# A change to a kernel

A Trainium2 kernel in raw Bass. Each change is traced through the code before it is run; then its result is given, and at the end why.

## The inputs

From the reference program:

~~~python
D_MODEL = 1024
BATCH = 1
SEQ = 512
DEPTH = 1
D_MIX = D_MODEL
D_ATTN = D_MIX // 2
D_LRU = D_MIX - D_ATTN
HEAD_DIM = 64
N_ATTN_HEADS = D_ATTN // HEAD_DIM
N_LRU_BLOCKS = 8
LRU_BLOCK = D_LRU // N_LRU_BLOCKS
CONV_WIDTH = 4
LRU_C = 8.0
Q_BLOCK = 128
N_GROUPS = 4
EXPERTS_PER_GROUP = 4
N_EXPERTS = N_GROUPS * EXPERTS_PER_GROUP
TOP_K_IN_GROUP = 2
D_EXPERT = D_MODEL // 2
LN_EPS = 1e-5
RMS_EPS = 1e-6
NEG_INF = -1e30
DEEPNORM_ALPHA = (2.0 * DEPTH) ** 0.25
DEEPNORM_BETA = (8.0 * DEPTH) ** -0.25
D_IN = 3 * D_ATTN + N_ATTN_HEADS + 2 * D_LRU
_first_inputs = first_inputs
_narrow_inputs = first_inputs
GRID_W = 64
CTX_LEN = 256
NA_HEADS = 8
NA_WIN_R = 8
NA_WIN_C = 16
GQA_HEADS = 8
GQA_KV_HEADS = 2
ROPE_THETA = 10000.0
N_EXPERTS_2 = 32
TOP_K = 4
D_FF = D_MODEL
SWIGLU_LIMIT = 7.0
SWIGLU_ALPHA = 1.702
EXPERT_BLOCK = 128
NORM_EPS = 1e-6
NA_WIDTH = NA_HEADS * HEAD_DIM
GQA_WIDTH = GQA_HEADS * HEAD_DIM
GQA_KV_WIDTH = GQA_KV_HEADS * HEAD_DIM
def setup_inputs(seed=0):
    out = dict(first_inputs(seed))
    for name, value in second_inputs(seed + 1).items():
        if name != "x":
            out[name + "_2"] = value
    return out
def setup_inputs(seed=0):
    import zlib
    import numpy as np
    out = dict(_drawn_inputs(seed))
    spreads = {}
    factors = {'ctx_2': 6.953,
     'c_ctx_2': 2.818,
     'b_mod_2': 8.0,
     'g_pre_mix_2': 8.0,
     'g_post_mix_2': 8.0,
     'g_pre_ffn_2': 8.0,
     'g_post_ffn_2': 28.038,
     'rpb_2': 51.382,
     'g_qnorm_2': 8.0,
     'g_knorm_2': 8.0,
     'b_router_2': 47.466,
     'b_gu_2': 43.319,
     'b_dn_2': 64.0}
    for name, (base, spread) in spreads.items():
        noise = np.random.default_rng([zlib.crc32(name.encode()), seed]).standard_normal(out[name].shape)
        drawn = base * np.exp(spread * noise) if base else spread * noise
        out[name] = __import__('jax').numpy.asarray(drawn.astype(out[name].dtype))
    for name, factor in factors.items():
        out[name] = (out[name] * factor).astype(out[name].dtype)
    return out
~~~

## The kernel

This version passes the check below. Parts that the changes do not touch are left out, as marked.

~~~python
from collections import namedtuple
from contextlib import ExitStack, contextmanager
import concourse.bass as bass
from concourse import mybir
F32 = mybir.dt.float32
F32R = mybir.dt.float32r
I32 = mybir.dt.int32
U32 = mybir.dt.uint32
ALU = mybir.AluOpType
ACT = mybir.ActivationFunctionType
AX = mybir.AxisListType
P = 128
D = 1024
KD = D // P
T = 512
# ... lines 16 to 24 left out
HI_SLOTS = 3
AHEAD = 2
CHUNK = 2048
ARENA = 24832
# ... lines 29 to 39 stand in the diff
        count[0] += 1
        ins.then_inc(sem, 1)
        eng.wait_ge(sem, count[0])
    return link
@contextmanager
def stage(nc):
    before = nc.snapshot_sems()
# ... lines 47 to 52 left out
def sems(nc, ctx, prefix, *names):
    return namedtuple("Semaphores", names)(*[nc.alloc_semaphore(name=f"{prefix}_{n}") for n in names])
# ... lines 55 to 57 left out
def stream_sems(nc, ctx, prefix, k, used=None, after=None, offset=0, more_hi=(), slots=SLOTS, split=1):
    s = Parts()
    s.hi_made = nc.alloc_semaphore(name=f"{prefix}_hi_made")
    s.lo_made = nc.alloc_semaphore(name=f"{prefix}_lo_made")
    s.chunk_used = used if used is not None else nc.alloc_semaphore(name=(f"{prefix}_chunk_used"))
    s.after, s.offset, s.ahead, s.ahead_landed = after, offset, 0, ()
# ... lines 64 to 66 left out
    s.landed = [nc.alloc_semaphore(name=(f"{prefix}_landed{i}")) for i in range(slots * split)]
# ... lines 68 to 70 left out
def load_chunk(sp, k, s, src, c, per=0, j=0):
# ... lines 72 to 74 left out
    dst = s.raw[c % slots]
    if len(src.shape) == 3:
        dst = dst.rearrange("p (a b) -> p a b", a=src.shape[1])
    sp.dma_start(dst, src).then_inc(s.landed[c % slots], 16)
def load_ahead(nc, k, block, name, srcs):
    if not srcs:
        return
    here = nc.alloc_semaphore(name=f"{name}_ahead")
    @block.sync
    def _(sp):
        for i, src in enumerate(srcs):
            sp.dma_start(k.ring[:, i, :].rearrange("p (a b) -> p a b", a=src.shape[1]), src).then_inc(here, 16)
        sp.wait_ge(here, 16 * len(srcs))
def landed(eng, s, c, per=0, j=0):
    slots = len(s.raw)
    if per == 0 and 0 <= c < s.ahead:
        if s.ahead_landed:
            eng.wait_ge(s.ahead_landed[c], 16)
# ... lines 93 to 95 left out
    eng.wait_ge(s.landed[c % slots], (per // slots) * 16 * j + 16 * (c // slots + 1))
def make_hi(act, k, s, c, per=0, j=0, whole=False):
    landed(act, s, c, per, j)
    if whole:
        act.wait_ge(s.hi_made, per * j + c)
        act.sem_inc(s.hi_made, 1)
# ... lines 102 to 105 left out
def make_lo(dve, k, s, c, per=0, j=0, whole=False):
    dve.wait_ge(s.hi_made, per * j + c + 1)
    if whole:
        dve.wait_ge(s.lo_made, per * j + c)
        dve.sem_inc(s.lo_made, 1)
        return
    dve.tensor_tensor(s.lo[c % len(s.lo)], s.raw[c % len(s.raw)], s.hi[c % len(s.hi)].bitcast(F32),
                      ALU.subtract).then_inc(s.lo_made, 1)
def chunk_halves(pe, k, s, c, width, per=0, j=0):
# ... lines 115 to 121 left out
    rows = [("conv_w", a["conv_w"].rearrange("o w (j p) -> (o w j) p", p=P)),
            ("conv_b", a["conv_b"].rearrange("o (j p) -> (o j) p", p=P)),
            ("b_rg", a["b_rg"].rearrange("o (j p) -> (o j) p", p=P)),
            ("b_ig", a["b_ig"].rearrange("o (j p) -> (o j) p", p=P)),
            ("lam", a["lru_lambda"].rearrange("o (j p) -> (o j) p", p=P)),
            ("g_lru", a["g_lru"].rearrange("o (j p) -> (o j) p", p=P)),
# ... lines 128 to 133 left out
    at = 0
# ... lines 135 to 139 left out
    at = COLUMNS[name][0] + j
# ... lines 141 to 144 left out
class Modulation:
    def __init__(self, nc, name, jobs, acc, pairs, slots, early):
        self.jobs, self.acc, self.pairs, self.slots = jobs, acc, pairs, slots
        self.s = sems(nc, None, name, "acc", "summed", "reduced", "chain", "put", "rows_turned", "rows_made")
        self.landed = [nc.alloc_semaphore(name=f"{name}_landed{i}") for i in range(len(slots))]
# ... lines 150 to 162 left out
        _, w, _, piece = self.jobs[c // KD][0:4]
        src = w[0, c % KD * P:(c % KD + 1) * P, piece * D:(piece + 1) * D]
        pool.dma_start(self.slots[slot], src).then_inc(self.landed[slot], 16)
    def accumulate(self, k, dve, u):
        for c in range(u * MOD_PER, min((u + 1) * MOD_PER, len(self.place))):
            i, kd = c // KD, c % KD
# ... lines 169 to 188 left out
    def put(self, k, dve, jobs):
        for i in jobs:
            _, _, block, piece, kind, target, gain, _ = self.jobs[i]
            at = block * NBIAS + piece * KD
            bias, total = k.bias_cols[:, at:at + KD], k.small[:, 96 + KD * (i % 2):96 + KD * (i % 2) + KD]
# ... lines 194 to 197 left out
            if kind == "plain":
                dve.tensor_tensor(target, total, bias, ALU.add).then_inc(self.s.put, 1)
# ... lines 200 to 210 left out
    def copy_rows(self, k, act):
        n = len(self.jobs)
        act.wait_ge(self.s.rows_turned, 1)
        act.activation(k.arena[0:n * KD, ROWS_AT:ROWS_AT + P], k.psum[0:n * KD, 6, 0:P], ACT.Copy).then_inc(self.s.rows_made, 1)
    def store_rows(self, k, sp):
        for i, job in enumerate(self.jobs):
            k.mod_stores += 1
            sp.dma_start(job[7].rearrange("o (k p) -> (o k) p", p=P),
                         k.arena[i * KD:(i + 1) * KD, ROWS_AT:ROWS_AT + P]).then_inc(k.mod_stored, 16)
ZEROS_AT = 24596
DECAY_AT = 3
def first_in(nc, k, a, xn, u, chunks, whole, ada, acc, later, held):
    rows, nrows = column_rows(a)
    outs = [(n, use, i) for n, ch in enumerate(chunks) for use in ch["uses"]
            for i in range(TT if use["kind"] == "T" else 2)]
    after = [sum(o[0] <= n for o in outs) for n in range(len(chunks))]
    at = k.small
# ... lines 228 to 238 left out
    with stage(nc) as ctx:
        s = sems(nc, ctx, "in1", "loaded", "made", "cols_turned", "copied", "sig", "done", "silu", "zero", "padded", "ready",
                 "root", "normed", "direct", "part", "acc", "summed", "reduced", "put", "turned", "whole", "u_hi", "u_lo",
                 "multiplied", "emptied", "chain", "chain_act", "lam", "lam_exp", "mod_ahead")
        x_landed = [nc.alloc_semaphore(name=f"in1_x{t}") for t in range(TT)]
        ada_landed = [nc.alloc_semaphore(name=f"in1_ada{c}") for c in range(2 * NQ)]
# ... lines 245 to 380 left out
        def _(act):
# ... lines 382 to 386 left out
            act.activation(k.silu[:], k.cols[:, COLUMNS["c1"][0]:COLUMNS["c1"][0] + 3 * KD], ACT.Sigmoid).then_inc(s.sig, 1)
# ... lines 388 to 415 left out
        def _(dve):
# ... lines 417 to 423 left out
            def accumulate(i, kd):
# ... lines 425 to 430 left out
                else:
                    dve.wait_ge(s.acc, 6 * i + kd - 2)
# ... lines 433 to 459 left out
            dve.wait_ge(s.sig, 1)
# ... lines 461 to 466 left out
            for t in range(TT):
                dve.tensor_scalar(xn[:, t, :], k.x[:, t, :], aggr[:, t, 0:1], rstd[:, t:t + 1],
                                  ALU.subtract, ALU.mult).then_inc(s.normed, 1)
# ... lines 470 to 494 left out
def normalise(nc, k, name, src, ntt, width, dst, centre, eps, gain=None, bias=None, store=None, gate=None):
    halves = width // 512
    with stage(nc) as ctx:
        s = sems(nc, ctx, name, "rows", "chain", "ready", "root", "done", "stored")
        at = k.small
# ... lines 500 to 569 left out
def column_chunk(w, first, width=256):
# ... lines 571 to 584 left out
def gates_and_lru(nc, k, a, u, z, rest, small, cumulate, xb, gb, xc, r, ig, gl, out, fixed, mod_rows, mod):
# ... lines 586 to 588 left out
    with stage(nc) as ctx:
# ... lines 590 to 633 left out
        def _(sp):
# ... lines 635 to 642 left out
            def load_mod(n):
                c, kd = mod_chunks[n]
# ... lines 645 to 713 left out
        def _(pe):
            def modulate(n):
                c, kd = mod_chunks[n]
# ... lines 717 to 809 left out
def attend(nc, k, name, spec, probs, turned, make, first=(), ahead=()):
# ... lines 811 to 823 left out
    at, m = {}, len(first)
# ... lines 825 to 836 left out
    logits = k.psum[:, 0:4, :].rearrange("p (b a) n -> p b (a n)", b=2)
    with stage(nc) as ctx:
# ... lines 839 to 949 left out
        def _(dve):
# ... lines 951 to 953 left out
            def find_max(u):
                h, t = u // TILES, u % TILES
                dve.wait_ge(s.scored, u + 1)
                if spec.bias is not None:
                    part, bias = spec.bias(logits[:, u % 2, :], h, t)
# ... lines 959 to 998 left out
def forgetting_attention(nc, k, a, q, kf, v, o, fixed, mod_rows, bias_rows, following, raw):
# ... lines 1000 to 1007 left out
    spec.splits, spec.bias, spec.late = False, None, {}
# ... lines 1009 to 1020 left out
        rows = slice(HD * (h % 2), HD * (h % 2) + HD)
        return o[rows, h // 2, :], None, rows
    spec.products, spec.mix, spec.out = products, mix, out
    def make(nc, ctx):
# ... lines 1025 to 1031 left out
        def sync(sp):
# ... lines 1033 to 1045 left out
            for b in range(4):
                row, half = (2, 2, 6, 6)[b], slice(512 * (b % 2), 512 * (b % 2) + 512)
# ... lines 1048 to 1086 left out
        def q_lo(eng, h):
            eng.wait_ge(s.q_hi, h + 1)
            dst, src = halves(h, 1)
            eng.tensor_tensor(dst, src, halves(h, 0)[0].bitcast(F32), ALU.subtract).then_inc(s.q_lo, 1)
        def key_hi(act, j):
            act.activation(k_hi[:, j, :], kf[:, j, :], ACT.Copy).then_inc(s.k_hi, 1)
        def key_lo(eng, j):
            eng.wait_ge(s.k_hi, j + 1)
            eng.tensor_tensor(k_lo[:, j, :], kf[:, j, :], k_hi[:, j, :].bitcast(F32), ALU.subtract).then_inc(s.k_lo, 1)
        def value_hi(act, i):
            act.activation(v_hi[:, 2 * i:2 * i + 2, :], v[:, 2 * i:2 * i + 2, :], ACT.Copy).then_inc(s.v_hi, 1)
        def value_lo(eng, i):
            eng.wait_ge(s.v_hi, i + 1)
            eng.tensor_tensor(v_lo[:, 2 * i:2 * i + 2, :], v[:, 2 * i:2 * i + 2, :],
                              v_hi[:, 2 * i:2 * i + 2, :].bitcast(F32), ALU.subtract).then_inc(s.v_lo, 1)
# ... lines 1102 to 1131 left out
def block_one_mixer(nc, k, a):
# ... lines 1133 to 1141 left out
    arena = k.arena
# ... lines 1143 to 1154 left out
    def put_f(dst, j0, offset=0, scale=1.0):
# ... lines 1156 to 1199 left out
    rows = [k.rows[:, 0, :]] + [k.ring[:, 4 + i // 2, D * (i % 2):D * (i % 2) + D] for i in range(4)]
# ... lines 1201 to 1203 left out
def wide(ap, axis, n):
    ap = ap.unsqueeze(axis)
    shape = list(ap.shape)
    shape[axis] = n
    return ap.broadcast_to(shape)
# ... lines 1209 to 1214 left out
def project_and_normalise(nc, k, name, first, mixed, weights, tmp, upper, lower, last, rows, routers, xn, u):
    W = sum(ws.shape[1] for ws, _ in routers)
    router, bias = router_weights(k, W), router_bias(k, W)
    at = k.small
# ... lines 1219 to 1223 left out
    two = lambda t: x_rows(k.psum[:, 2 * (t % 2):2 * (t % 2) + 2, :])
    x_rows = lambda ap: ap.rearrange("p a n -> p (a n)")
    with stage(nc) as ctx:
        s = sems(nc, ctx, name, "rows", "router", "last", "w_hi", "w_lo", "multiplied", "emptied", "chain", "squared1", "inverted1",
                 "rooted1", "mixed", "squared2", "inverted2", "rooted2", "done", "turned", "put", "scored", "stored", "m_hi", "m_lo", "b_squared", "b_summed",
                 "meant1", "meant2", "columns", "summed", "b_inverted", "b_rooted", "half", "part")
        block = ctx.enter_context(nc.Block())
        @block.sync
        def _(sp):
            if first:
                sp.dma_start(k.pair[0:4 * KD, 0, 0:P], first.columns[1]).then_inc(s.columns, 16)
            if last is not None:
                sp.dma_start(raw[3].rearrange("p (a b) -> p a b", a=last.shape[1]), last).then_inc(s.last, 16)
            for dst, src in rows:
                sp.dma_start(dst, src.partition_broadcast(P)).then_inc(s.rows, 16)
            c = 0
            for ws, bs in routers:
# ... lines 1241 to 1243 left out
                sp.dma_start(bias[:, c:c + n], bs.partition_broadcast(P)).then_inc(s.router, 16)
# ... lines 1245 to 1412 left out
        def _(dve):
# ... lines 1414 to 1480 left out
            if first:
                for kk in range(KD):
                    if kk % 2 == 0:
                        c = kk // 2
                        dve.wait_ge(s.w_hi, c + 1)
                        dve.tensor_tensor(lo[c], raw[c], hi[c].bitcast(F32), ALU.subtract).then_inc(s.w_lo, 1)
                    dve.wait_ge(s.m_hi, kk + 1)
                    dve.scalar_tensor_tensor(out=mixed[1][kk], in0=first.whole[kk], scalar=first.gain[kk],
                                             in1=mixed[0][kk].bitcast(F32), op0=ALU.mult, op1=ALU.subtract).then_inc(s.m_lo, 1)
# ... lines 1490 to 1498 left out
            for c in range(lower, 4):
                if c >= upper:
                    dve.wait_ge(s.w_hi, c - upper + 1)
                dve.tensor_tensor(lo[c], raw[c], hi[c].bitcast(F32), ALU.subtract).then_inc(s.w_lo, 1)
# ... lines 1503 to 1514 left out
def route(nc, k, name, experts, top, groups, m):
    E, G = experts, groups
    W = E + G
    R = k.route
    NI = R.max_items + 1
# ... lines 1520 to 1525 stand in the diff
        s = sems(nc, ctx, name, "chain", "gexp_in", "gexp", "wexp_in", "wexp", "chosen",
                 "ranked", "slots", "listed", "items", "logits", "weighed", "comb", "placed", "slot_hot", "con_landed",
                 "con_squared", "con_ready", "con_root", "con_scaled", "con_turned")
        con = m.context
        at = [0]
        def take(*shape):
            n = 1
            for x in shape:
                n *= x
            ap = k.arena[:, ROUTE_AT + at[0]:ROUTE_AT + at[0] + n]
            at[0] += n
            if len(shape) == 1:
                return ap
            letters = "abcd"[:len(shape)]
            return ap.rearrange(f"p ({' '.join(letters)}) -> p {' '.join(letters)}",
                                **{x: y for x, y in zip(letters, shape)})
        bias, logits = router_bias(k, W), take(TT, W)
        scores, cand = take(TT, E), take(TT, E)
# ... lines 1544 to 1546 left out
        counts, blocks, upto, start = take(E), take(E), take(E), take(E)
        pos, posf, cmp = take(TT, E), take(TT, top), take(NI, E)
        pos_i, slot_i, item_i, slot_f, item_f = (take(TT, top) for _ in range(5))
        place, dest, empty = take(TT, top), take(NI), take(NI)
        slot_hot, item_hot = take(TT * top, P), take(TT * top, columns)
        shares = [take(TT, E) for _ in range(top)]
        row, far = take(NI), take(NI)
        if G:
            g_cand, g_hot, g_best, g_shift, g_total = (
                take(TT, G), take(TT, G), take(TT), take(TT, G), take(TT))
        block = ctx.enter_context(nc.Block())
        @block.sync
        def _(sp):
            if con is not None:
                sp.dma_start(con.rows, con.src).then_inc(s.con_landed, 16)
            if biased:
                b_up, b_down = m.bias
# ... lines 1564 to 1575 stand in the diff
        @block.gpsimd
        def _(pool):
            pool.memset(k.arena[:, 0:D], 0.0)
            if biased:
                pool.wait_ge(s.weighed, 1)
                for r in range(top):
                    pool.tensor_tensor(shares[r], chosen[:, r], wide(R.weight[:, :, r], 2, E), ALU.mult).then_inc(s.comb, 1)
                for r in range(1, top):
                    pool.wait_ge(s.comb, top + r - 1)
                    pool.tensor_tensor(k.comb[:] if r == top - 1 else shares[0], shares[0], shares[r],
                                       ALU.add).then_inc(s.comb, 1)
            pool.wait_ge(s.placed, 1)
            for t in range(TT):
# ... lines 1589 to 1594 stand in the diff
            pe.matmul(k.psum[:, 1, 0:(TT + 1) * E], k.before[:], picked.rearrange("p t e -> p (t e)"), start=True, stop=False)
            for t in range(TT):
                ins = pe.matmul(k.psum[:, 1, (t + 1) * E:(TT + 1) * E], k.ones[:], wide(picked[:, t, :], 1, TT - t),
                                start=False, stop=t == TT - 1)
# ... lines 1599 to 1636 left out
        def _(dve):
# ... lines 1638 to 1650 left out
            dve.sem_inc(s.logits, 1)
            if G:
                glog = logits[:, :, 0:G]
                first_max(glog, G, g_best, g_cand, g_hot)
                dve.tensor_tensor(g_shift, glog, wide(g_best, 2, G), ALU.subtract).then_inc(s.gexp_in, 1)
                sel = wide(g_hot, 3, E // G)
# ... lines 1657 to 1677 left out
            dve.sem_inc(s.chosen, 1)
            dve.tensor_tensor(shifted, best, wide(best[:, :, 0], 2, top), ALU.subtract).then_inc(s.wexp_in, 1)
# ... lines 1680 to 1685 left out
            dve.sem_inc(s.weighed, 1)
# ... lines 1687 to 1703 left out
            dve.sem_inc(s.items, 1)
# ... lines 1705 to 1715 left out
            dve.sem_inc(s.placed, 1)
# ... lines 1717 to 1733 left out
            link(dve.scalar_tensor_tensor(out=row, in0=listed, scalar=-1.0, in1=empty, op0=ALU.add, op1=ALU.add))
            link(dve.scalar_tensor_tensor(out=far, in0=dest, scalar=float(SKIP), in1=row, op0=ALU.mult, op1=ALU.add))
            if biased:
                link(dve.tensor_copy(R.ids[:, 0:NI], far))
                link(dve.tensor_tensor(dest, dest, row, ALU.add))
# ... lines 1739 to 1744 left out
def chunks_ahead(m):
    return min(SLOTS * m.split, 2 * KD * m.width * m.split // CHUNK)
def up_chunks(m, e, part):
    w, first = part
    rows = w[bass.ds(e, 1)].rearrange(m.row_view, p=P)
    per = CHUNK // m.split // m.width
# ... lines 1751 to 1756 stand in the diff
    FK = m.width // P
    SPLIT = m.split
    KPC, KPD = CHUNK // SPLIT // m.width, CHUNK // SPLIT // D
    BANKS = m.width // 512
# ... lines 1761 to 1765 left out
    biased = m.bias is not None
    at = [0]
    def take(n, rounded=False, rows=P):
        at[0] += n
        return (k.arena_r if rounded else k.arena)[0:rows, at[0] - n:at[0]]
    def tiles(n, rounded=False):
        return take(n * P, rounded).rearrange("p (k n) -> p k n", k=n)
    xg = take(D)
    xw = [tiles(KD) for _ in range(2)] if WHOLE else None
    x_hi, x_lo = [tiles(KD, True) for _ in range(2)], [tiles(KD, True) for _ in range(2)]
    h = take(m.width)
    gate, sig, prod = (take(m.width) for _ in range(3))
    h_hi, h_lo = tiles(FK, True), tiles(FK, True)
# ... lines 1779 to 1791 stand in the diff
        return SPLIT * (n + 1) - 1
    def up_banks(half):
        return k.psum[:, UP + BANKS * half:UP + BANKS * (half + 1), :].rearrange("p b n -> p (b n)")
    def turned_banks(tile, n):
# ... lines 1796 to 1803 stand in the diff
        block = ctx.enter_context(nc.Block())
        PAIRS = (R.max_items - 1) // 2
        @block.sync
        def _(sp):
# ... lines 1808 to 1811 left out
            def down(e, c0, per, j):
                for q in range(nB):
                    src = m.down[bass.ds(e, 1), q * P * KPD:(q + 1) * P * KPD, :]
                    load_chunk(sp, k, ss, src.rearrange("a (k p) n -> p (a k) n", p=P), c0 + q, per, j)
            def expert(j):
                return sp.value_load(R.expert_i[0:1, bass.ds(j, 1)], min_val=0, max_val=m.experts - 1)
            n = sp.value_load(R.last[0:1, 0:1], min_val=0, max_val=R.max_items - 1) + 1
            e = expert(0)
            up(e, m.gate, 0, 0, 0)
            up(e, m.up, nA, 0, 0)
            if biased:
                for i, t in enumerate((3, 0, 1, 2)):
                    sp.wait_ge(s.y_made, i + 1)
                    sp.dma_start(m.y[t * P:(t + 1) * P, :], first_y[t]).then_inc(R.y_ready, 16)
            with sp.Fori(0, PAIRS) as i:
# ... lines 1827 to 1832 stand in the diff
                        up(e, m.up, nA, PER, j)
            down(expert(n - 1), -nB, PER, n)
            then.sync(sp, PER * n)
        @block.gpsimd
        def _(pool):
            n = pool.value_load(R.last[0:1, 0:1], min_val=0, max_val=R.max_items - 1) + 1
            def gather(j, first=False):
                if not first:
                    pool.wait_ge(s.gathered, 16 * j)
                pool.tensor_copy(idx, R.ids[:, bass.ds(j, 1)]).then_inc(s.idx, 1)
# ... lines 1843 to 1845 left out
                pool.sem_inc(s.settled, 1)
                pool.indirect_dma_start(xg, None, m.x, bass.IndirectOffsetOnAxis(ap=idx.bitcast(U32), axis=0),
                                        bounds_check=T - 1, oob_is_err=False).then_inc(s.gathered, 16)
            def scatter(j):
                pool.wait_ge(s.y_stored, 16 * j + 16)
                pool.tensor_copy(to_row, R.dest[:, bass.ds(j, 1)]).then_inc(s.to_row, 1)
                pool.wait_ge(s.to_row, j + 1)
                pool.wait_ge(s.y_put, j + 2)
                pool.sem_inc(s.settled, 1)
                rows, place = ysb.rearrange("p h n -> p (h n)"), bass.IndirectOffsetOnAxis(ap=to_row.bitcast(U32), axis=0)
                if biased:
                    pool.indirect_dma_start(m.y, place, rows, None, compute_op=ALU.add).then_inc(s.y_stored, 16)
# ... lines 1858 to 1874 stand in the diff
            pool.sem_inc(s.finished, 1)
        @block.tensor
        def _(pe):
            n = pe.value_load(R.last[0:1, 0:1], min_val=0, max_val=R.max_items - 1) + 1
            def turn_x(j, first=False):
                pe.wait_ge(s.gathered, 16 * j + 16)
                if not first:
                    pe.wait_ge(s.h_lo, j - 1)
# ... lines 1883 to 1887 left out
            def turn_h(j):
                pe.wait_ge(s.h_part, j + 1)
# ... lines 1890 to 1893 left out
                ins.then_inc(s.h_turned, 1)
            def up(p, half, c0, per, j, before=None):
                for i in range(KD // KPC):
                    c = c0 + i
                    if before is not None and i == HT_BEFORE:
# ... lines 1899 to 1908 stand in the diff
                            out = k.psum[:, UP + BANKS * half + b, :]
                            cols = slice(512 * b, 512 * b + 512)
                            if c in WHOLE:
                                raw = ss.raw[c % SLOTS].rearrange("p (a b) -> p a b", b=m.width)[:, kk, cols]
# ... lines 1913 to 1919 stand in the diff
                for q in range(nB):
                    w = chunk_halves(pe, k, ss, c0 + q, D, per, jj)
                    if q == 0:
                        pe.wait_ge(s.y_put, j + 1)
                    for kk in range(KPD):
                        kf = KPD * q + kk
                        for hf in range(2):
                            ins = split3(pe, k.psum[:, YB + hf, :], (h_hi[:, kf, :], h_lo[:, kf, :]),
                                         [x[:, kk, hf * 512:(hf + 1) * 512] for x in w],
                                         kf == 0, kf == FK - 1)
                    ins.then_inc(ss.chunk_used, 1)
            if biased:
                for t in range(TT):
# ... lines 1933 to 1939 stand in the diff
                        ins = pe.matmul(k.psum[:, 2 * t + hf, :], comb_t[rows], b_down[rows, 512 * hf:512 * hf + 512],
                                        start=True, stop=True)
                ins.then_inc(s.y_summed, 1)
            if biased:
                pe.wait_ge(s.y_made, 1)
            turn_x(0, True)
# ... lines 1946 to 1955 stand in the diff
                ins = pe.transpose(k.psum[:, TB + kk // 4, (kk % 4) * P:(kk % 4 + 1) * P],
                                   xg[:, kk * P:(kk + 1) * P], k.ident[:])
            ins.then_inc(s.x_turned, 1)
            up(0, 1, nA, 0, 0)
            with pe.Fori(0, PAIRS) as i:
                for p in (1, 2):
                    j = 2 * i + p
# ... lines 1963 to 1970 stand in the diff
                        pe.wait_ge(s.part_read, 2 * j)
                        up(p % 2, 1, nA, PER, j)
            turn_h(n - 1)
# ... lines 1974 to 1976 left out
        def _(act):
            n = act.value_load(R.last[0:1, 0:1], min_val=0, max_val=R.max_items - 1) + 1
# ... lines 1979 to 1987 left out
            def sigmoid(j, free=True):
                if m.swiglu:
                    act.wait_ge(s.part_read, 2 * j + 1)
                    if free:
                        act.wait_ge(s.scaled, j)
                    act.activation(sig, gate, ACT.Sigmoid, scale=1.702).then_inc(s.sig, 1)
                else:
                    if free:
                        act.wait_ge(s.part_read, 2 * j)
                    act.activation(sig, up_banks(0), ACT.Sigmoid).then_inc(s.sig, 1)
            def read_h(j):
# ... lines 1999 to 2004 stand in the diff
                               ACT.Copy, scale=R.share[:, bass.ds(j, 1)] if biased else 1.0).then_inc(s.y_put, 1)
            if biased:
                act.wait_ge(s.comb_turned, 1)
                for t in range(TT):
                    act.activation(comb_t[32 * t:32 * t + m.experts], k.psum[0:m.experts, YB, t * P:(t + 1) * P],
                                   ACT.Copy).then_inc(s.comb_read, 1)
            make_hi(act, k, ss, 0)
            if biased:
                act.wait_ge(s.y_summed, 1)
                for t in (3, 0, 1, 2):
                    act.activation(first_y[t], k.psum[:, 2 * t:2 * t + 2, :].rearrange("p b n -> p (b n)"),
                                   ACT.Copy).then_inc(s.y_made, 1)
            make_hi(act, k, ss, 1)
            read_x(0, 0, False)
            for c in range(nA + nC):
                if c >= 2:
                    make_hi(act, k, ss, c, whole=c in WHOLE)
                if c == nA - 1:
                    read_x(1, 1)
                if c == nA + after(1):
# ... lines 2025 to 2030 stand in the diff
                    with act.If(j < n):
                        for l in range(PER):
                            c = l - nB
# ... lines 2034 to 2043 stand in the diff
            make = [make_hi(act, k, ss, -nB + q, PER, n) for q in range(min(nB, HI_SLOTS * SPLIT))]
            read_h(n - 1)
            for q in range(len(make), nB):
                make_hi(act, k, ss, -nB + q, PER, n)
            act.wait_ge(ss.chunk_used, PER * n + FIRST)
            put_y(n - 1)
            then.scalar(act)
# ... lines 2051 to 2059 stand in the diff
                    dve.wait_ge(s.x_whole, j + 1)
                part, banks = turned_banks(x_lo[p], KD)
                dve.tensor_tensor(part, banks, turned_banks(x_hi[p], KD)[0].bitcast(F32), ALU.subtract).then_inc(s.x_lo, 1)
            def lo_h(j):
                dve.wait_ge(s.h_hi, j + 1)
                part, banks = turned_banks(h_lo, FK)
                dve.tensor_tensor(part, banks, turned_banks(h_hi, FK)[0].bitcast(F32), ALU.subtract).then_inc(s.h_lo, 1)
            def clip_gate(j, used):
                dve.wait_ge(ss.chunk_used, used + FIRST)
                dve.tensor_scalar(gate, up_banks(0), 7.0, None, ALU.min).then_inc(s.part_read, 1)
            def glu_gate(j):
                dve.wait_ge(s.sig, j + 1)
                dve.tensor_tensor(gate, gate, sig, ALU.mult).then_inc(s.scaled, 1)
            def glu_up(j, used):
                dve.wait_ge(ss.chunk_used, used + FIRST)
                dve.tensor_scalar(prod, up_banks(1), 7.0, -7.0, ALU.min, ALU.max).then_inc(s.part_read, 1)
                dve.wait_ge(s.part_read, 2 * j + 2)
                dve.wait_ge(s.scaled, j + 1)
                dve.scalar_tensor_tensor(out=h, in0=prod, scalar=1.0, in1=gate, op0=ALU.add,
                                         op1=ALU.mult).then_inc(s.h_part, 1)
            def silu_gate(j):
                dve.wait_ge(s.sig, j + 1)
                dve.tensor_tensor(prod, up_banks(0), sig, ALU.mult).then_inc(s.part_read, 1)
            def silu_up(j, used):
                dve.wait_ge(ss.chunk_used, used + FIRST)
                dve.wait_ge(s.part_read, 2 * j + 1)
                dve.tensor_tensor(h, prod, up_banks(1), ALU.mult).then_inc(s.part_read, 1)
                dve.wait_ge(s.part_read, 2 * j + 2)
# ... lines 2088 to 2104 stand in the diff
                if c >= 1:
                    make_lo(dve, k, ss, c, whole=c in WHOLE)
                if c == nA - 1:
# ... lines 2108 to 2116 left out
            if biased:
                dve.wait_ge(R.y_ready, 16 * TT)
            with dve.Fori(0, PAIRS) as i:
                for p in (1, 2):
                    j = 2 * i + p
                    with dve.If(j < n):
                        for l in range(PER):
# ... lines 2124 to 2133 left out
                                clip_gate(j, PER * j - nB + nA)
                            if l == nA + after(2):
                                if m.swiglu:
# ... lines 2137 to 2144 stand in the diff
            else:
                silu_up(n - 1, PER * n - nB)
            make_lo(dve, k, ss, -nB, PER, n)
# ... lines 2148 to 2151 left out
def combine_and_normalise(nc, k, a, y, gate_dram, xn, ahead, con, finished, chunk_used, offset):
    R = k.route
    got = k.arena[:, 4096:4096 + 2 * TT * D].rearrange("p (m d) -> p m d", d=D)
    gate, gain, bias = k.rows[:, 0, :], k.rows[:, 1, :], k.pair.rearrange("p a n -> p (a n)")
    at = k.small
# ... lines 2157 to 2161 left out
    landed_y = [nc.alloc_semaphore(name=f"cx_y{i}") for i in range(2 * TT)]
    c = sems(nc, None, "ck", "multiplied", "emptied")
    landed_w = [nc.alloc_semaphore(name=f"ck_w{i}") for i in range(len(con.chunks))]
# ... lines 2165 to 2168 left out
        for i, (_, kind) in enumerate(con.chunks):
# ... lines 2170 to 2182 left out
    def sync(sp, chunks):
# ... lines 2184 to 2186 left out
        sp.dma_start(gate, gate_dram[0].partition_broadcast(P)).then_inc(s.gate, 16)
        sp.dma_start(gain, a["ln2_g"][0].partition_broadcast(P)).then_inc(s.affine, 16)
        sp.dma_start(bias, a["ln2_b"][0].partition_broadcast(P)).then_inc(s.affine, 16)
        sp.wait_ge(chunk_used, chunks + offset)
        for i, (src, _) in enumerate(con.chunks):
            if i == 2:
                sp.wait_ge(finished, 1)
# ... lines 2194 to 2198 left out
        for i, src in enumerate(ahead):
            sp.dma_start(k.ring[:, i, :].rearrange("p (a b) -> p a b", a=src.shape[1]), src).then_inc(s.weights, 16)
# ... lines 2201 to 2293 left out
    then = Parts()
    then.sync, then.tensor, then.scalar, then.vector = sync, tensor, scalar, vector
    return then
def combine_and_store(nc, k, y, gain_dram, gate_dram, out, finished, *rest):
    R = k.route
# ... lines 2299 to 2303 left out
    landed_y = [nc.alloc_semaphore(name=f"cs_y{i}") for i in range(TT)]
    HALF = D // 2
    def sync(sp, chunks):
        sp.dma_start(gain, gain_dram.partition_broadcast(P)).then_inc(s.rows, 16)
        sp.dma_start(gate, gate_dram.partition_broadcast(P)).then_inc(s.rows, 16)
        sp.wait_ge(finished, 1)
# ... lines 2310 to 2355 left out
    then = Parts()
    then.sync, then.tensor, then.scalar, then.vector = sync, lambda pe: None, scalar, vector
# ... lines 2358 to 2361 left out
    c.rows = k.arena[:, 16384:16384 + TC * D].rearrange("p (t d) -> p t d", t=TC)
# ... lines 2363 to 2412 left out
    at = k.ring[:, 4:6, :].rearrange("p a n -> p (a n)")
# ... lines 2414 to 2417 left out
    rows = flat.rearrange("p (m c) -> p m c", c=48)
# ... lines 2419 to 2423 left out
    half = NH * GRID_H // 2
# ... lines 2425 to 2459 left out
def second_in(nc, k, a, xn, u, chunks, qb, kb, tables, ahead):
    outs = []
    for n, ch in enumerate(chunks):
        ch["width"] = 256
        for use in ch["uses"]:
            count = use["tokens"] // P if use["kind"] == "T" else 2
            outs += [(n, use, i) for i in range(count)]
    after = [sum(o[0] <= n for o in outs) for n in range(len(chunks))]
# ... lines 2468 to 2478 left out
    with stage(nc) as ctx:
        s = sems(nc, ctx, "in2", "multiplied", "emptied", "turned", "whole", "u_hi", "u_lo", "rot_loaded", "q_mean", "q_root",
                 "k_mean", "k_root", "rotated", "bias_loaded", "chain", "chain_act")
        stored = [nc.alloc_semaphore(name=f"in2_stored{i}") for i in range(4)]
# ... lines 2483 to 2486 left out
        def _(sp):
            for n, ch in enumerate(chunks):
                if n == 4:
                    for t, name in zip(tables, ("cos_table", "sin_table")):
                        sp.dma_start(t, a[name].rearrange("(t p) a f -> p t a f", p=P)).then_inc(s.rot_loaded, 16)
                    sp.dma_start(g_q, a["g_qnorm_2"][0].partition_broadcast(P)).then_inc(s.rot_loaded, 16)
                    sp.dma_start(g_k, a["g_knorm_2"][0].partition_broadcast(P)).then_inc(s.rot_loaded, 16)
# ... lines 2494 to 2645 left out
def neighbour_attention(nc, k, a, qa, ka, va, oat):
# ... lines 2647 to 2666 left out
        for at, c0, c1 in pieces:
# ... lines 2668 to 2671 left out
    def bias(logits, h, t):
# ... lines 2673 to 2684 left out
        rows = slice(HD * (h % 2), HD * (h % 2) + HD)
        return oat[0][rows, h // 2, :], oat[1][rows, h // 2, :], rows
    spec.products, spec.bias, spec.mix, spec.out = products, bias, mix, out
# ... lines 2688 to 2773 left out
    spec.bias = None
    def asked(h):
        dst, rows = queries[:, h % 2, :], slice(HD, P)
# ... lines 2777 to 2789 left out
        rows = slice(HD * (h % 2), HD * (h % 2) + HD)
# ... lines 2791 to 2921 left out
    def use_f(dst, j0, first, uu, tokens, scale=1.0):
# ... lines 2923 to 2967 left out
    rows = [k.arena[:, 20480 + D * i:20480 + D * (i + 1)] for i in range(4)]
# ... lines 2969 to 2985 left out
        def sb(name, shape, dtype=F32):
# ... lines 2987 to 2994 left out
        k.ident, k.ones, k.before, k.causal = (sb(n, [P, P]) for n in ("ident", "ones", "before", "causal"))
        k.neg_sel = sb("neg_sel", [P, NH, P])
        k.iota, k.token, k.half_row = sb("iota", [P, P]), sb("token", [P, TT]), sb("half_row", [64, 1])
        k.rows = sb("rows", [P, 2, D])
# ... lines 2999 to 3008 left out
        k.arena, k.arena_r = sb_twice("arena", [P, ARENA])
        k.psum = ctx.enter_context(nc.psum_tensor("psum_all", [P, 8, 512], F32))
        k.route = Parts()
        k.route.expert_i, k.route.expert_f = sb("expert_i", [P, 48], I32), sb("expert_f", [P, 48])
# ... lines 3013 to 3049 left out
~~~

## The check

Each version is built for the chip and then run in the instruction-level simulator with its race detector on. The run must end, and the outputs must be finite and agree with the reference within bounds. A version can fail by a data race, a semaphore race, a deadlock, NaN or inf, wrong values, a read of memory that it has not written, or a refusal by the build. The simulator fills memory that was never written with NaN and refuses most reads of bytes that still belong to an earlier tile.

## Change 1, to the kernel above

~~~diff
--- before.py
+++ after.py
@@ -29,11 +29,12 @@
 ROWS_AT = 24700
 ROUTE_AT = 8192
 SKIP = 4096
+BIAS_AT = 22528
 CONTEXT_BANKS = (4, 5, 6, 0)
-def split3(eng, out, a, b, start, stop):
-    eng.matmul(out, a[0], b[0], start=start, stop=False)
-    eng.matmul(out, a[0], b[1], start=False, stop=False)
-    return eng.matmul(out, a[1], b[0], start=False, stop=stop)
+def split3(eng, out, a, b, start, stop, seeded=False):
+    eng.matmul(out, a[0], b[0], start=start, stop=False, skip_group_check=seeded)
+    eng.matmul(out, a[0], b[1], start=False, stop=False, skip_group_check=seeded)
+    return eng.matmul(out, a[1], b[0], start=False, stop=stop, skip_group_check=seeded)
 def chain(eng, sem):
     count = [0]
     def link(ins):
@@ -1520,6 +1521,7 @@
     R.ahead_landed = [nc.alloc_semaphore(name=f"{name}_ahead{i}") for i in range(chunks_ahead(m))]
     R.y_ready = nc.alloc_semaphore(name=f"{name}_y_ready")
     R.bias_landed = nc.alloc_semaphore(name=f"{name}_bias_landed")
+    R.row_landed = [nc.alloc_semaphore(name=f"{name}_row_landed{i}") for i in range(2)]
     biased = m.bias is not None
     columns = 2 * NI if biased else NI
     with stage(nc) as ctx:
@@ -1564,12 +1566,13 @@
                 for t in range(TT):
                     sp.dma_start(k.pair[32 * t:32 * t + m.experts].rearrange("p a d -> p (a d)"), b_down
                                  ).then_inc(R.bias_landed, 16)
-                sp.wait_ge(s.logits, 1)
-                for half in range(2):
-                    sp.dma_start(k.rows[32 * half:32 * half + m.experts].rearrange("p a d -> p (a d)"), b_up
-                                 ).then_inc(R.bias_landed, 16)
             sp.wait_ge(s.items, 1)
             e = sp.value_load(R.expert_i[0:1, 0:1], min_val=0, max_val=E - 1)
+            if biased:
+                sp.wait_ge(s.logits, 1)
+                for i in range(2):
+                    row = e if i == 0 else sp.value_load(R.expert_i[0:1, 1:2], min_val=0, max_val=E - 1)
+                    sp.dma_start(bias_row(k, i), b_up[bass.ds(row, 1)]).then_inc(R.row_landed[i], 16)
             raw = pieces([k.ring[:, i, :] for i in range(SLOTS)], m.split)
             for c, src in enumerate(first_chunks(m, e)):
                 sp.dma_start(raw[c].rearrange("p (a b) -> p a b", a=src.shape[1]), src).then_inc(R.ahead_landed[c], 16)
@@ -1589,6 +1592,9 @@
                 for r in range(top):
                     pool.tensor_scalar(slot_hot[:, t * top + r, :], k.iota[:], slot_f[:, t, r:r + 1], None,
                                        ALU.is_equal).then_inc(s.slot_hot, 1)
+            if biased:
+                pool.wait_ge(R.row_landed[0], 16)
+                pool.partition_broadcast(bias_wide(k), bias_row(k, 0))
         @block.tensor
         def _(pe):
             pe.wait_ge(s.chosen, 1)
@@ -1751,6 +1757,10 @@
     return [rows[:, i * per:(i + 1) * per, first:first + m.width] for i in range(KD // per)]
 def first_chunks(m, e):
     return (up_chunks(m, e, m.gate) + up_chunks(m, e, m.up))[0:chunks_ahead(m)]
+def bias_row(k, parity):
+    return k.rows[32 * parity:32 * parity + 1].rearrange("p a d -> p (a d)")
+def bias_wide(k):
+    return k.arena[:, BIAS_AT:BIAS_AT + 2 * D]
 Experts = namedtuple("Experts", "width experts top gate up down row_view bias down_bias swiglu whole x y context split")
 def experts(nc, k, name, m, ending):
     R = k.route
@@ -1779,13 +1789,11 @@
     ysb = take(D).rearrange("p (h n) -> p h n", h=2)
     idx, to_row = take(1).bitcast(I32), take(1).bitcast(I32)
     if biased:
-        bias_hl = take(m.bias[0].shape[1], True)
-        bias_raw = k.rows[0:64].rearrange("p a d -> p (a d)")
-        sel_up = [take(P, True) for _ in range(2)]
+        seeds = [bias_wide(k)[:, half * m.width:(half + 1) * m.width] for half in range(2)]
         b_down, comb_t = k.pair.rearrange("p a d -> p (a d)"), take(P)
         first_y = [prod, h, take(D), take(D)]
     more_hi = [take(CHUNK, True) for _ in range(SLOTS - HI_SLOTS)]
-    assert at[0] <= ARENA
+    assert at[0] <= (BIAS_AT if biased else ARENA)
     FIRST = SLOTS * SPLIT
     UP, YB, TB = 0, 4, 6
     def after(n):
@@ -1796,8 +1804,8 @@
         return tile.rearrange("p k n -> p (k n)"), k.psum[:, TB:TB + n // 4, :].rearrange("p b n -> p (b n)")
     with stage(nc) as ctx:
         s = sems(nc, ctx, name, "idx", "to_row", "settled", "gathered", "x_turned", "x_whole", "x_hi", "x_lo", "part_read",
-                 "scaled", "line_done", "sig", "h_part", "h_turned", "h_hi", "h_lo", "y_put", "y_stored", "bias_hi",
-                 "bias_lo", "bias_zero", "sel_up", "comb_turned", "comb_read", "y_summed", "y_made", "finished")
+                 "scaled", "line_done", "sig", "h_part", "h_turned", "h_hi", "h_lo", "y_put", "y_stored", "bias_wide",
+                 "seeded", "comb_turned", "comb_read", "y_summed", "y_made", "finished")
         ss = stream_sems(nc, ctx, name, k, offset=FIRST, more_hi=more_hi, split=SPLIT)
         ss.ahead, ss.ahead_landed = chunks_ahead(m), R.ahead_landed
         then = ending(nc, s.finished, ss.chunk_used, FIRST)
@@ -1827,6 +1835,10 @@
                 for p in (1, 2):
                     j = 2 * i + p
                     with sp.If(j < n):
+                        if biased:
+                            sp.wait_ge(s.bias_wide, 2 * j - 1)
+                            sp.dma_start(bias_row(k, (p + 1) % 2), m.bias[0][bass.ds(expert(j + 1), 1)]
+                                         ).then_inc(R.row_landed[(p + 1) % 2], 16)
                         e = expert(j)
                         up(e, m.gate, -nB, PER, j)
                         down(expert(j - 1), nA - nB, PER, j)
@@ -1858,17 +1870,28 @@
                 else:
                     pool.indirect_dma_start(m.y, place, rows, None, bounds_check=m.top * T - 1,
                                             oob_is_err=False).then_inc(s.y_stored, 16)
+            def widen(half, j, parity, count):
+                pool.wait_ge(R.row_landed[parity], 16 * count)
+                pool.wait_ge(s.seeded, 2 * j - 1 + half)
+                pool.sem_inc(s.settled, 1)
+                row = bias_row(k, parity)[:, half * m.width:(half + 1) * m.width]
+                pool.partition_broadcast(seeds[half], row).then_inc(s.bias_wide, 1)
             pool.sem_inc(s.y_put, 1)
             pool.dma_start(m.y[4 * T:4 * T + P, 0:TT], k.token[:]).then_inc(s.y_stored, 16)
             gather(0, True)
             gather(1)
             if biased:
+                widen(0, 1, 1, 1)
+                widen(1, 1, 1, 1)
                 pool.wait_ge(R.y_ready, 16 * TT)
             with pool.Fori(0, PAIRS) as i:
                 for p in (1, 2):
                     j = 2 * i + p
                     with pool.If(j < n):
                         gather(j + 1)
+                        if biased:
+                            widen(0, j + 1, (p + 1) % 2, i + 2)
+                            widen(1, j + 1, (p + 1) % 2, i + 2)
                         scatter(j - 1)
             scatter(n - 1)
             pool.wait_ge(s.y_stored, 16 * n + 16)
@@ -1899,10 +1922,7 @@
                         before()
                     w = chunk_halves(pe, k, ss, c, m.width, per, j)
                     if i == 0 and biased:
-                        for b in range(BANKS):
-                            at_col = (BANKS * half + b) * 512
-                            pe.matmul(k.psum[:, UP + BANKS * half + b, :], sel_up[p], bias_hl[:, at_col:at_col + 512],
-                                      start=True, stop=False)
+                        pe.wait_ge(s.seeded, 2 * j + half + 1)
                     for kk in range(KPC):
                         kd = KPC * i + kk
                         for b in range(BANKS):
@@ -1913,7 +1933,7 @@
                                 ins = pe.matmul(out, xw[p][:, kd, :], raw, start=kd == 0 and not biased, stop=kd == KD - 1)
                                 continue
                             ins = split3(pe, out, (x_hi[p][:, kd, :], x_lo[p][:, kd, :]), [x[:, kk, cols] for x in w],
-                                         kd == 0 and not biased, kd == KD - 1)
+                                         kd == 0 and not biased, kd == KD - 1, biased)
                     ins.then_inc(ss.chunk_used, 1)
             def down(j, c0, per, jj):
                 pe.wait_ge(s.h_lo, jj)
@@ -1933,7 +1953,7 @@
                     ins = pe.transpose(k.psum[0:m.experts, YB, t * P:(t + 1) * P], k.comb[:, t, :], k.ident[:])
                 ins.then_inc(s.comb_turned, 1)
                 pe.wait_ge(s.comb_read, TT)
-                pe.wait_ge(R.bias_landed, 96)
+                pe.wait_ge(R.bias_landed, 64)
                 for hf in range(2):
                     for t in range(TT):
                         rows = slice(32 * t, 32 * t + m.experts)
@@ -1946,10 +1966,6 @@
             if biased:
                 pe.wait_ge(s.y_made, TT)
             pe.wait_ge(s.x_lo, 1)
-            if biased:
-                pe.wait_ge(s.bias_zero, 1)
-                pe.wait_ge(s.bias_lo, 1)
-                pe.wait_ge(s.sel_up, 1)
             up(0, 0, 0, 0, 0)
             pe.wait_ge(s.gathered, 32)
             for kk in range(KD):
@@ -1963,8 +1979,6 @@
                     with pe.If(j < n):
                         pe.wait_ge(s.x_lo, j + 1)
                         pe.wait_ge(s.part_read, 2 * j - 1)
-                        if biased:
-                            pe.wait_ge(s.sel_up, j + 1)
                         up(p % 2, 0, -nB, PER, j, before=lambda: turn_h(j - 1))
                         down(j - 1, nA - nB, PER, j)
                         turn_x(j + 1)
@@ -1999,6 +2013,10 @@
                 act.wait_ge(s.h_turned, j + 1)
                 part, banks = turned_banks(h_hi, FK)
                 act.activation(part, banks, ACT.Copy).then_inc(s.h_hi, 1)
+            def seed(half, j):
+                act.wait_ge(s.bias_wide, 2 * j - 1 + half)
+                act.wait_ge(s.part_read, 2 * j - 1 + half)
+                act.activation(up_banks(half), seeds[half], ACT.Copy).then_inc(s.seeded, 1)
             def put_y(j):
                 act.wait_ge(s.y_stored, 16 * j + 16)
                 act.activation(ysb.rearrange("p h n -> p (h n)"), k.psum[:, YB:YB + 2, :].rearrange("p b n -> p (b n)"),
@@ -2025,6 +2043,8 @@
                     if not m.swiglu:
                         act.wait_ge(ss.chunk_used, FIRST + nA)
                     sigmoid(0, False)
+                    if biased:
+                        seed(0, 1)
             with act.Fori(0, PAIRS) as i:
                 for p in (1, 2):
                     j = 2 * i + p
@@ -2034,10 +2054,14 @@
                             make_hi(act, k, ss, c, PER, j, c in WHOLE)
                             if l == HT_BEFORE + after(1):
                                 read_h(j - 1)
+                                if biased:
+                                    seed(1, j)
                             if l == nA + after(2):
                                 if not m.swiglu:
                                     act.wait_ge(ss.chunk_used, PER * j + (FIRST - nB + nA))
                                 sigmoid(j)
+                                if biased:
+                                    seed(0, j + 1)
                         act.wait_ge(ss.chunk_used, PER * j + (FIRST + nA))
                         put_y(j - 1)
                         read_x(j + 1, (p + 1) % 2)
@@ -2051,9 +2075,6 @@
         @block.vector
         def _(dve):
             n = dve.value_load(R.last[0:1, 0:1], min_val=0, max_val=R.max_items - 1) + 1
-            def select(dst, j, sem):
-                dve.tensor_scalar(dst[0:64, :], wide(k.half_row[:, 0], 1, P), R.expert_f[0:64, bass.ds(j, 1)], None,
-                                  ALU.is_equal).then_inc(sem, 1)
             def lo_x(j, p):
                 dve.wait_ge(s.x_hi, j + 1)
                 if WHOLE:
@@ -2088,17 +2109,9 @@
                 dve.sem_inc(s.h_part, 1)
             dve.sem_inc(ss.chunk_used, FIRST)
             if biased:
-                dve.memset(bias_hl[64:P, :].bitcast(F32), 0.0)
-                for sel in sel_up:
-                    ins = dve.memset(sel[64:P, :].bitcast(F32), 0.0)
-                ins.then_inc(s.bias_zero, 1)
-                dve.wait_ge(R.bias_landed, 96)
-                dve.tensor_copy(bias_hl[0:64, :], bias_raw).then_inc(s.bias_hi, 1)
-                dve.wait_ge(s.bias_hi, 1)
-                dve.tensor_tensor(bias_hl[32:64, :], bias_raw[32:64, :], bias_hl[32:64, :].bitcast(F32),
-                                  ALU.subtract).then_inc(s.bias_lo, 1)
-                select(sel_up[0], 0, s.sel_up)
-                select(sel_up[1], 1, s.sel_up)
+                for half in range(2):
+                    dve.wait_ge(s.y_made, half + 2)
+                    dve.tensor_copy(up_banks(half), seeds[half]).then_inc(s.seeded, 1)
             make_lo(dve, k, ss, 0)
             lo_x(0, 0)
             for c in range(nA + nC):
@@ -2137,8 +2150,6 @@
                                     glu_gate(j)
                                 else:
                                     silu_gate(j)
-                        if biased:
-                            select(sel_up[(p + 1) % 2], j + 1, s.sel_up)
                         lo_x(j + 1, (p + 1) % 2)
             if m.swiglu:
                 glu_up(n - 1, PER * n - nB)
~~~

### Trace

1. Hunks in order.
 - `BIAS_AT = 22528`, and `split3` gains `seeded`, passed on as `skip_group_check`.
 - Route semaphores: adds `R.row_landed[0..1]`.
 - Route sync: two whole-table loads into `k.rows` become one row each for items 0 and 1, at partitions 0 and 32.
 - Route Pool: broadcasts row 0 to arena 22528..24575.
 - `bias_row` and `bias_wide` are new. `seeds` replaces `bias_hl` and `sel_up`, and the assert bound becomes `BIAS_AT`.
 - Semaphores `bias_wide` and `seeded` replace four old ones.
 - Sync loop: a row DMA for item j+1. Pool: `widen` before and inside the loop.
 - PE: bias matmuls on banks 0..3 become a wait on `seeded`; `bias_landed` 96 becomes 64; three other waits go.
 - ACT: `seed(half, j)` copies into banks 0,1 or 2,3. DVE: two initial copies replace the bias split and the selects.

2. Do the accumulate bits allow a nonzero seed? The Trainium skill's PSUM page says VectorE and ScalarE writes do not change the bits, and that a matmul without `first_mm` adds only where a bit is set. Before item 0, PE runs `pe.matmul(k.psum[:, 2 * t + hf, :], ..., start=True, stop=True)` for t 0..3 and hf 0..1. Every bank is written over 512 columns and 128 partitions, so all bits in banks 0..3 end set. Later `start=True` groups are in YB (4,5), and transposes are in TB (6,7). The first up matmul has `start=kd == 0 and not biased`, which is False. Nothing printed clears banks 0..3 again, so the seed is added.

3. First seeds. `y_made` increments run t=3,0,1,2. DVE waits 2 for half 0 (t=0, banks 0,1 read) and 3 for half 1 (t=1, banks 2,3 read). PE waits `seeded` 1 and then 2. The route broadcast has no increment, but its reader is in the next stage's block; how the block end is lowered is not printed. The row it reads has `pool.wait_ge(R.row_landed[0], 16)`.

4. Can ACT's increment of `seeded` pass DVE's second? `seed(0,1)` waits `bias_wide` ≥ 1, which needs only `seeded` ≥ 1. It also waits `part_read` ≥ 1, which comes from DVE `clip_gate(0)`, queued after both DVE copies on a strict FIFO engine. That second wait closes the question.

5. `seeded` values: item j half h makes 2j+h+1. `widen(h, j)` waits 2j-1+h, which is the previous item's copy of that half: `widen(0,1)` 1, `widen(1,1)` 2, `widen(0,2)` 3. `seed(h,j)` waits `bias_wide` 2j-1+h: 1, 2, 3. The overwrites of `seeds` are ordered.

6. PSUM reuse. `seed(0,j+1)` waits `part_read` 2j+1, clip_gate(j). `seed(1,j)` waits 2j, glu_up(j-1)'s bank read. PE waits 2j+1+half before accumulating. No two engines hold one bank.

7. Row slots. Item j+1 goes to `(p + 1) % 2`. Item 2 (i=0, p=1) is the second landing of slot 0, item 3 (p=2) the second of slot 1; count `i + 2` = 2 for both. At i=5 it is the seventh for both, count 7. The DMA waits `bias_wide` 2j-1, while item j-1's last read made 2j-2. Covered.

8. Deadlock? In trip j, sync loads row j+1 once `bias_wide` ≥ 2j-1 (Pool trip j-1). `widen(0,j+1)` needs `seeded` 2j+1 (ACT trip j-1), and `widen(1,j+1)` needs 2j+2, `seed(1,j)`, early in ACT trip j. `seed(0,j+1)` later in trip j needs 2j+1 of `bias_wide`. Pool's `scatter(j-1)` comes after both and `put_y(j-1)` after the seeds. No cycle shows.

9. `bias_landed`: four b_down loads make 64, matching the new wait. `take` keeps the rest below 22528 by assert. In route, the takes start at 8192; with E=32, top=4 and at most 48 columns (`expert_i` has 48), the large ones are 2048 + 1536 + 1536, so they stay well short of 22528. ROWS_AT and ZEROS_AT lie above 24576.

10. Last trip, j = n-1. Sync evaluates `expert(j + 1)`, that is `expert_i[n]`, one past the last real item. The old sync read stopped at `expert(n - 1)`; only `expert_f` was compared at j+1, where any number was harmless. Is the value at n at most 31? The lines that fill `expert_i` are left out, so this stays open. If it were 32, the read would leave the table.

11. Still at the last trip: `widen(0,n)` and `widen(1,n)` both run. `widen(0,n)` makes `bias_wide` 2n-1, awaited by `seed(0,n)`. `widen(1,n)` makes 2n and reads `bias_row` columns 1024..2047, which is `k.rows[row, 1, :]`. Who waits for 2n? `seed(1,n)` never runs, sync's last wait is 2n-3, and PE and DVE never wait on `bias_wide`.

12. Who writes `k.rows` next? After the loop sync runs `down(expert(n - 1), ...)`, then `then.sync(sp, PER * n)`. `combine_and_store` starts with `sp.dma_start(gain, ...)` and `sp.dma_start(gate, ...)`, both before `sp.wait_ge(finished, 1)`. The definitions of `gain` and `gate` are left out. Each is D wide on 128 partitions and is filled while the experts' arena and ring are live. `k.pair` viewed as one row holds a single D. The sibling ending uses `k.rows[:, 0, :]` and `k.rows[:, 1, :]` for two such rows, again loaded without a wait on `finished`. So `k.rows` is the likely home here.

13. Does another path order `widen(1,n)` before those DMAs? On Pool it precedes `scatter(n-2)`, which leads to `put_y(n-1)` and `finished`, but sync waits for `finished` only after the two DMAs. Its other waits are for chunk reuse, for `y_made` before the loop and for `bias_wide` up to 2n-3. Chunks of trip n-1 depend on ACT past `seed(0,n)`, which needs `widen(0,n)` only. `down(n-2)` on PE waits `y_put` n-1, that is `put_y(n-3)`, which needs no later Pool work. Hence the Pool read of columns 1024..2047 and the DMA write of that half are unordered. In the old code `k.rows` was read only by DVE at the start, before `lo` chunk 0, so sync's chunk waits covered it.

14. Remaining: a broadcast from partition 32 on Pool. The skill does not say what source start `partition_broadcast` accepts. SBUF to SBUF on GpSimd breaks no stated rule. The WHOLE branch lacks `skip_group_check`; whether the biased experts use whole chunks is not printed.

15. Weighing. Seeding, bits, counts and slots hold. Two risks remain, both in the last trip: the row index `expert_i[n]`, and the unawaited `widen(1,n)` against the ending's early loads into `k.rows`. The second rests on more printed evidence and holds for every schedule if the ending uses `k.rows`. The forecast is a data race on `k.rows`, between the surplus last broadcast and the ending's gain or gate load.

Verdict before the run: it fails with a data race (chance of passing: 36 in 100).

### Result

The version failed with a data race.

~~~text
RaceCondition: Serialization hazard (Pool instruction with Q7 core 2 reading SBUF partitions 32-47 then Pool instruction with Q7 core 0 reading SBUF partitions 32-47): the earlier instruction completes at semaphore $129 >= 32 and engine Pool has only waited for $129 >= 16 when the current instruction issues; two Q7 cores both reading, or both writing, the same 16 SBUF partitions at the same time can corrupt data and hang the Pool engine (seen on trn2 hardware). Make the Pool engine wait for the earlier instruction's completion before it issues the current one.
Earlier instruction:
I-12208 :  PL DMACopy out=[dt.float32@sb_arena_set:[[24832, 128], [1, 1024]]] in=[dt.float32@xn_dram_set:[[1024, 512], [1, 1024]], dt.uint32@sb_arena_set+12288:[[24832, 128], [1, 1]], R[Pool_val_511_12206]] queue=qPoolDynamic mode=Copy oob_is_err=False cce_op=AluOpType.bypass single_packet=False ant_dge_precooked=False  update:S[e2_gathered]+=16
Current instruction:
I-12212 :  PL PartitionBroadcast out=[dt.float32@sb_arena_set+22528:[[24832, 128], [1, 1024]]] in=[dt.float32@sb_rows_set+65536:[[2048, 1], [1, 1024]]] isa_opcode=240 verify=True op_name=PartitionBroadcast _channels=128  update:S[e2_bias_wide]++1
~~~

## Trying a fix

I-12208 is `gather(1)`, whose `e2_gathered` reaches 32; its index tile is read by core 2 on partitions 32-47. I-12212 is `widen(0, 1, 1, 1)`: its source offset 65536 is 32 rows of 2048, so core 0, counted from the operand's start, reads those partitions too. Pool has waited only for 16, in `gather(1)`. The change's `bias_row` at partition 32 set this off. Pool needs `gathered` 32 first, and in trip j 16j + 32, plus `y_stored` 16j for `scatter(j - 2)`. The mirror slip follows: `tensor_copy(idx, ...)` or `tensor_copy(to_row, ...)` can read there while a broadcast still does, so `widen` waits for its own 2j - 1 + half. Waiting keeps both slots. Separately, steps 11 to 13 leave `widen(1, n)` unawaited; sync takes `bias_wide` 2n before the ending.

~~~diff
--- before.py
+++ after.py
@@ -1845,4 +1845,6 @@
                         up(e, m.up, nA, PER, j)
             down(expert(n - 1), -nB, PER, n)
+            if biased:
+                sp.wait_ge(s.bias_wide, 2 * n)
             then.sync(sp, PER * n)
         @block.gpsimd
@@ -1877,4 +1879,5 @@
                 row = bias_row(k, parity)[:, half * m.width:(half + 1) * m.width]
                 pool.partition_broadcast(seeds[half], row).then_inc(s.bias_wide, 1)
+                pool.wait_ge(s.bias_wide, 2 * j - 1 + half)
             pool.sem_inc(s.y_put, 1)
             pool.dma_start(m.y[4 * T:4 * T + P, 0:TT], k.token[:]).then_inc(s.y_stored, 16)
@@ -1882,4 +1885,6 @@
             gather(1)
             if biased:
+                pool.wait_ge(s.gathered, 32)
+                pool.wait_ge(s.y_stored, 16)
                 widen(0, 1, 1, 1)
                 widen(1, 1, 1, 1)
@@ -1891,4 +1896,6 @@
                         gather(j + 1)
                         if biased:
+                            pool.wait_ge(s.gathered, 16 * j + 32)
+                            pool.wait_ge(s.y_stored, 16 * j)
                             widen(0, j + 1, (p + 1) % 2, i + 2)
                             widen(1, j + 1, (p + 1) % 2, i + 2)
~~~

Both sides of each broadcast are now closed on Pool, and every awaited DMA or broadcast has already been issued, so those waits add no cycle. Sync's 2n needs `seed(1, n - 1)`, or DVE's second copy when n is 1; neither needs the ending. The largest remaining risk is `expert_i[n]`, whose filling lines are left out, followed by what the build and simulator make of seeded banks and a source at partition 32. A pass is more likely than not. Chance of passing: 68 in 100.

The patched version passed the check.

The run confirms the patched version as a whole; it was not run on a chip. It cures the fault, and orders more than needed: where the source is slot 0, core 0 reads partitions 0-15 in the broadcast and in the gather alike, so this rule asks for no wait there. "Pool needs ... plus `y_stored`" is unproven: no message names those waits, and trip 1's 16 is the token store, not a scatter. Sync's wait rests on left-out `gain` and `gate`, and no run tested it alone. Given up: overlap of broadcasts with Pool's next work or outstanding DMAs.

## Why change 1 failed

The deciding rule is the message's own: two Q7 cores must not both read the same 16 partitions at once. The Trainium skill's GPSIMD page adds that consecutive Pool instructions are no barrier between cores. A chip is exposed to the same corruption or hang. Before the change DVE handled the bias rows, and the printed lines had no Pool compute operand starting at partition 32 beside a gather.

The trace in hindsight. Right outcome, wrong cause: the deciding steps 11 to 13 pair `widen(1,n)` with the ending's row loads, while the message names `gather(1)` and `widen(0,1)`. Step 14 noted the start at partition 32 but asked only whether it is accepted, not which core reads there. Step 15 is false in "Two risks remain": the hazard that the message names is a third. Step 1 is false in "three other waits go": four PE wait lines go, on `bias_zero`, `bias_lo` and twice `sel_up`. The `k.rows` race rests on left-out definitions and no run showed it; the patched version orders it. The doubt of step 10 is settled for the simulator only, as the patched version keeps `expert(j + 1)`.

To carry over. When a change adds a Pool instruction whose operand starts at a partition other than 0, map its Q7 cores from that start and check that a wait or an explicit drain on Pool covers the completion of earlier Pool work, indirect DMAs included, in which a different core also reads, or also writes, the same 16 partitions. Check the later Pool instructions against it in the same way.
